# A change to a kernel

A Trainium2 kernel in raw Bass. Each change is traced through the code before it is run; then its result is given, and at the end why.

## The inputs

From the reference program:

~~~python
D_MODEL = 1024
BATCH = 1
SEQ = 2048
DEPTH = 1
CONV_WIDTH = 1024
CONV_KERNEL = 31
N_HEADS = 8
QK_NOPE_DIM = 128
QK_ROPE_DIM = 64
V_DIM = 128
Q_LORA_RANK = 256
KV_LORA_RANK = 256
ATTN_WIDTH = N_HEADS * V_DIM
ROPE_THETA = 10000.0
Q_BLOCK = 128
EPS = 1e-6
IN_SIZES = (
    CONV_WIDTH,
    CONV_WIDTH,
    CONV_WIDTH,
    Q_LORA_RANK,
    KV_LORA_RANK,
    QK_ROPE_DIM,
    ATTN_WIDTH,
    D_MODEL,
    D_MODEL,
)
IN_COLS = 3 * CONV_WIDTH + Q_LORA_RANK + KV_LORA_RANK + QK_ROPE_DIM + ATTN_WIDTH + 2 * D_MODEL
kernel_name = 'hybrid_conformer_mla_block'
_drawn_inputs = setup_inputs
def setup_inputs(seed: int = 0) -> dict:
    key = jax.random.key(seed)
    ks = jax.random.split(key, 24)
    f32 = jnp.float32
    def nrm(k, shape, fan_in, mult=1.0):
        return jax.random.normal(k, shape, f32) * (mult * fan_in ** -0.5)
    def gain(k, shape):
        return 1.0 + 0.02 * jax.random.normal(k, shape, f32)
    x = jax.random.normal(ks[0], (BATCH, SEQ, D_MODEL), f32)
    c = jax.random.normal(ks[1], (BATCH, D_MODEL), f32)
    offsets = jax.random.randint(ks[2], (BATCH, 1), 0, 2048, jnp.int32)
    positions = (offsets + jnp.arange(SEQ, dtype=jnp.int32)[None, :]).astype(jnp.int32)
    return {
        'x': x,
        'c': c,
        'positions': positions,
        'w_ada': nrm(ks[3], (DEPTH, D_MODEL, 3 * D_MODEL), D_MODEL, 0.5),
        'b_ada': 0.02 * jax.random.normal(ks[4], (DEPTH, 3 * D_MODEL), f32),
        'norm_w': gain(ks[5], (DEPTH, D_MODEL)),
        'w_in': nrm(ks[6], (DEPTH, D_MODEL, IN_COLS), D_MODEL),
        'conv_w': nrm(ks[7], (DEPTH, CONV_KERNEL, CONV_WIDTH), CONV_KERNEL),
        'conv_b': 0.02 * jax.random.normal(ks[8], (DEPTH, CONV_WIDTH), f32),
        'conv_ln_w': gain(ks[9], (DEPTH, CONV_WIDTH)),
        'conv_ln_b': 0.02 * jax.random.normal(ks[10], (DEPTH, CONV_WIDTH), f32),
        'w_conv_out': nrm(ks[11], (DEPTH, CONV_WIDTH, D_MODEL), CONV_WIDTH),
        'q_norm_w': gain(ks[12], (DEPTH, Q_LORA_RANK)),
        'w_uq': nrm(ks[13], (DEPTH, Q_LORA_RANK, N_HEADS * (QK_NOPE_DIM + QK_ROPE_DIM)), Q_LORA_RANK),
        'kv_norm_w': gain(ks[14], (DEPTH, KV_LORA_RANK)),
        'w_ukv': nrm(ks[15], (DEPTH, KV_LORA_RANK, N_HEADS * (QK_NOPE_DIM + V_DIM)), KV_LORA_RANK),
        'w_attn_out': nrm(ks[16], (DEPTH, ATTN_WIDTH, D_MODEL), ATTN_WIDTH),
        'w_out': nrm(ks[17], (DEPTH, D_MODEL, D_MODEL), D_MODEL),
        'final_norm_w': gain(ks[18], (D_MODEL,)),
    }
def setup_inputs(seed=0):
    import zlib
    import numpy as np
    out = dict(_drawn_inputs(seed))
    spreads = {}
    factors = {'b_ada': 8.0,
     'norm_w': 8.0,
     'conv_b': 28.959,
     'conv_ln_w': 39.264,
     'conv_ln_b': 39.882,
     'q_norm_w': 8.0,
     'w_uq': 5.661,
     'kv_norm_w': 8.0,
     'final_norm_w': 8.573}
    for name, (base, spread) in spreads.items():
        noise = np.random.default_rng([zlib.crc32(name.encode()), seed]).standard_normal(out[name].shape)
        drawn = base * np.exp(spread * noise) if base else spread * noise
        out[name] = __import__('jax').numpy.asarray(drawn.astype(out[name].dtype))
    for name, factor in factors.items():
        out[name] = (out[name] * factor).astype(out[name].dtype)
    return out
~~~

## The kernel

This version passes the check below. Parts that the changes do not touch are left out, as marked.

~~~python
from contextlib import ExitStack
import concourse.bass as bass
from concourse import mybir
ALU = mybir.AluOpType
ACT = mybir.ActivationFunctionType
AX = mybir.AxisListType
F32 = mybir.dt.float32
F32R = mybir.dt.float32r
BF16 = mybir.dt.bfloat16
I32 = mybir.dt.int32
P = 128
D = 1024
KT = D // P
S = 2048
TC = 512
NC_ = S // TC
TAPS = 31
H = 8
NOPE, ROPE, VD = 128, 64, 128
LAT = 256
LT = LAT // P
CONVW = 1024
C_VAL, C_GLU, C_AGATE = 0, CONVW, 2 * CONVW
C_CQ = 3 * CONVW
# ... lines 25 to 33 left out
R_C, R_NORM, R_BADA, R_CONVB, R_LNW, R_LNB, R_QN, R_KVN, R_END = 0, 8, 16, 40, 48, 56, 64, 66, 68
# ... lines 35 to 38 left out
class Kernel:
    def __init__(self, nc, ctx, ins, out):
        self.nc, self.out = nc, out
        self.x, self.c, self.positions, self.freqs = ins["x"], ins["c"], ins["positions"], ins["freqs"]
        self.w_ada, self.b_ada, self.norm_w, self.w_in = ins["w_ada"], ins["b_ada"], ins["norm_w"], ins["w_in"]
        self.conv_w, self.conv_b = ins["conv_w"], ins["conv_b"]
# ... lines 45 to 50 left out
        self.gate_dram = dram("gate_dram", [P, D], F32)
# ... lines 52 to 60 left out
        self.v_dram = dram("v_dram", [H * P, S // P, VD], F32)
        self.attn_dram = dram("attn_dram", [D, S], F32)
        self.yb_dram = dram("yb_dram", [D, S], F32)
        self.merged_dram = dram("merged_dram", [D, S], F32)
        sb = lambda n, s, d: ctx.enter_context(nc.sbuf_tensor(n, s, d))
        self.ident = sb("ident", [P, P], F32)
        self.ident16 = sb("ident16", [P, P], BF16)
        self.mask = sb("mask", [P, P], BF16)
        self.mean_mat = sb("mean_mat", [P, P], F32)
# ... lines 70 to 109 stand in the diff
        x_scaled = sem("x_scaled")
        x_turned = sem("x_turned")
        full_done = sem("full_done")
        hi_done = sem("hi_done")
        lo_done = sem("lo_done")
# ... lines 115 to 142 stand in the diff
                pool.memset(k.mask[:], 0.0).then_inc(consts, 1)
                pool.memset(k.mean_mat[:], 1.0 / D).then_inc(consts, 1)
                pool.memset(k.eps[:], EPS).then_inc(consts, 1)
                pool.wait_ge(consts, 4)
                pool.affine_select(out=k.ident[:], in_=k.ident[:], compare_op=ALU.not_equal, fill=1.0, base=0,
                                   pattern=[[-1, P]], channel_multiplier=1).then_inc(consts, 1)
                pool.affine_select(out=k.mask[:], in_=k.mask[:], compare_op=ALU.is_ge, fill=NEG, base=0,
# ... lines 150 to 194 stand in the diff
                                  ALU.add).then_inc(ada_vec, 1)
                dve.wait_ge(ada_vec, 2)
# ... lines 197 to 218 stand in the diff
                pe.wait_ge(params_in, 16 * (len(rows) + 1))
                pe.transpose(ps_par[:, 0:R_END], prm[:], k.ident[0:R_END, 0:R_END]).then_inc(params_t, 1)
                for t in range(KT):
# ... lines 222 to 255 stand in the diff
    PER = 6
    KINDS = ["glu", "val", "ga", "gb", "agate", "bgate"]
    COLS = {"glu": C_GLU, "val": C_VAL, "ga": C_GA, "gb": C_GB, "agate": C_AGATE, "bgate": C_BGATE}
    OUTS = {"ga": k.ga_dram, "gb": k.gb_dram, "agate": k.agate_dram, "bgate": k.bgate_dram}
    FUNC = {"glu": ACT.Sigmoid, "val": ACT.Copy, "ga": ACT.Sigmoid, "gb": ACT.Sigmoid,
            "agate": ACT.Silu, "bgate": ACT.Silu}
    PAD = TAPS - 1
    TWO_PI = 6.283185307179586
    C1 = 6.28125
    C2 = float(round((TWO_PI - C1) * 2.0 ** 20) / 2.0 ** 20)
    C3 = TWO_PI - C1 - C2
# ... lines 267 to 279 stand in the diff
        acc = sb("acc", [P, S], F32)
        sg = sb("sg", [P, S], F32)
        lat = sb("lat", [P, LT, S], F32)
# ... lines 283 to 289 left out
        sq = acc[:].rearrange("p (i t n) -> p i t n", i=2, t=LT)
        ps = ctx.enter_context(nc.psum_tensor("ps_proj", [P, 2 * NC_, TC], F32))
        raw_in = [sem(f"raw_in{i}") for i in range(2)]
# ... lines 293 to 295 left out
        chunk_out = sem("chunk_out")
# ... lines 297 to 308 left out
        mean_mm = sem("mean_mm")
        rooted = sem("rooted")
        inverted = sem("inverted")
        scaled = sem("lat_scaled")
# ... lines 313 to 319 stand in the diff
                    sp.dma_start(raw[slot][:, :, to:to + n], w_in[:, :, C_KPE + at:C_KPE + at + n]).then_inc(raw_in[slot], 16)
            else:
                sp.dma_start(raw[slot][:], w_in[:, :, col:min(col + D + P, k.w_in.shape[2])][:, :, bass.ds(step, P)]).then_inc(raw_in[slot], 16)
        PRE_RAW = [2 + 3, 2]
        def raw_count(i, q):
            return 16 * (PRE_RAW[(PRE + q) % 2] + q // 2 + 1) + i * (16 * PER // 2)
        with nc.Block() as block:
# ... lines 327 to 334 stand in the diff
                    sp.wait_ge(chunk_out, q_chunks + NC_)
                    sp.dma_start(dst, lat[:, LT - 1, :]).then_inc(stored, 16)
                for t in range(PRE):
                    sp.wait_ge(lo_made, t + 1)
                    if t + 2 < PRE:
                        tile_weights(sp, t % 2, pre_cols[t + 2], swap=(t + 2 == PRE - 1))
                    else:
                        q = t + 2 - PRE
                        tile_weights(sp, t % 2, COLS[KINDS[q]])
# ... lines 344 to 377 left out
            def _(act):
# ... lines 379 to 395 left out
                for t in range(PRE):
                    for c in range(NC_):
                        x = lat[:, :, c * TC:(c + 1) * TC]
                        if t in (LT, 2 * LT):
                            n = (t // LT - 1) * NC_ + c
                            act.wait_ge(mean_mm, n + 1)
                            act.activation(sq[:, n % 2, 1, :], ps[:, NC_ + c, :], ACT.Sqrt, scale=D / LAT,
                                           bias=k.eps[:]).then_inc(rooted, 1)
# ... lines 404 to 428 left out
                with act.Fori(0, H) as i:
                    n_stored = 0
                    for q, kind in enumerate(KINDS):
                        bank = (PRE + q) % 2 * NC_
                        for c in range(NC_):
# ... lines 434 to 446 left out
                            act.activation(dst, ps[:, bank + c, :], FUNC[kind]).then_inc(chunk_out, 1)
# ... lines 448 to 452 left out
            def _(pool):
                pool.memset(halfpi[:], TWO_PI / 4).then_inc(filled, 1)
                pool.memset(u[:, 0:PAD], 0.0).then_inc(filled, 1)
                pool.wait_ge(filled, 2)
                pool.sem_inc(glu_used, 1)
                def split_lo(n_made, slot):
# ... lines 459 to 468 stand in the diff
                            pool.wait_ge(chunk_out, i * (PER * NC_) + (PRE + 2) * NC_)
                            pool.tensor_tensor(u[:, PAD:], u[:, PAD:], sg[:], ALU.mult).then_inc(glu_used, 1)
                        split_lo(i * PER + (PRE + q + 3), (PRE + q) % 2)
            @block.vector
            def _(dve):
                dve.wait_ge(pos_in, 32)
                cs = ang[0:ROPE, :]
                for n, angle in enumerate([
                        lambda: dve.tensor_copy(ang, kpe.bitcast(I32)),
                        lambda: dve.tensor_scalar(ang, ang, freqs[:, 0:1], None, ALU.mult),
# ... lines 479 to 488 left out
                def sum_squares(n):
                    dve.wait_ge(squared, n + 1)
                    dve.tensor_tensor(sq[:, n % 2, 0, :], sq[:, n % 2, 0, :], sq[:, n % 2, 1, :],
                                      ALU.add).then_inc(summed, 1)
                def normalise(n):
                    a, c = divmod(n, NC_)
                    root = sq[:, n % 2, 1, :]
                    x = lat[:, :, c * TC:(c + 1) * TC]
                    dve.wait_ge(rooted, n + 1)
                    dve.reciprocal(root, root).then_inc(inverted, 1)
                    dve.wait_ge(inverted, n + 1)
                    for t in range(LT):
                        ins = dve.scalar_tensor_tensor(x[:, t, :], x[:, t, :], k.prm_t[:, NORM[a] + t:NORM[a] + t + 1],
                                                       root, ALU.mult, ALU.mult)
# ... lines 503 to 515 stand in the diff
                dve.tensor_tensor(kpe[0:ROPE, :], kpe[0:ROPE, :], ang[0:ROPE, :], ALU.mult).then_inc(kpe_step, 1)
                dve.wait_ge(kpe_step, 2)
                dve.tensor_tensor(kpe[0:ROPE, :], kpe[0:ROPE, :], turns[0:ROPE, :], ALU.add).then_inc(kpe_step, 1)
                for c in range(2):
                    dve.wait_ge(part_hi_done, 2 * NC_ + c + 1)
                    dve.tensor_tensor(part_lo[0:ROPE].rearrange("p t n -> p (t n)"),
                                      kpe[0:ROPE, c * KPE_HALF:(c + 1) * KPE_HALF],
                                      part_hi[0:ROPE].rearrange("p t n -> p (t n)").bitcast(F32),
                                      ALU.subtract).then_inc(part_lo_done, 1)
                dve.sem_inc(conv_done, 1)
                dve.sem_inc(conv_out, 16)
                with dve.Fori(0, H) as i:
                    dve.wait_ge(glu_used, i + 2)
                    dve.wait_ge(conv_out, i * 16 + 16)
                    tap = lambda n: k.taps_t[:, bass.ds(i * TAPS + n, 1)]
                    dve.tensor_scalar(acc[:], u[:, 0:S], tap(0), k.prm_t[:, bass.ds(i + R_CONVB, 1)],
                                      ALU.mult, ALU.add).then_inc(conv_tap, 1)
                    for n in range(1, TAPS):
                        dve.wait_ge(conv_tap, i * (TAPS - 1) + n)
                        ins = dve.scalar_tensor_tensor(acc[:], u[:, n:n + S], tap(n), acc[:],
                                                       ALU.mult, ALU.add)
# ... lines 537 to 551 stand in the diff
                        for t in range(KT):
                            mm = split3(pe, out, w_hi[slot][:, t, :], w_lo[slot][:, t, :],
                                        k.h_hi[:, t, c * TC:(c + 1) * TC], k.h_lo[:, t, c * TC:(c + 1) * TC],
                                        t == 0, t == KT - 1)
# ... lines 556 to 563 stand in the diff
def value_phase(k):
    nc = k.nc
    V_BANKS = 8
    SLOTS = 3
    QB = TC // P
    HALVES = H * VD // TC
    HH = TC // VD
    TT = S // P
    with ExitStack() as ctx:
# ... lines 573 to 578 stand in the diff
        ps = ctx.enter_context(nc.psum_tensor("ps_v", [P, V_BANKS, TC], F32))
        raw_in = [sem(f"wv_in{i}") for i in range(HALVES)]
        ckv_in = [sem(f"ckv_in{c}") for c in range(NC_)]
        next_in = sem("next_in")
        w_hi_made, w_lo_made = sem("wv_hi_made"), sem("wv_lo_made")
        v_mm = sem("v_mm")
# ... lines 585 to 590 stand in the diff
            for j in range(TT):
                eng.wait_ge(v_mm, j * HALVES + half + 1)
                if j >= SLOTS:
                    eng.wait_ge(v_out[j % SLOTS], 16 * (j // SLOTS))
                copy(v[j % SLOTS][:, half * TC:(half + 1) * TC],
                     ps[:, (j * HALVES + half) % V_BANKS, :]).then_inc(v_done[half], 1)
        with nc.Block() as block:
            @block.sync
            def _(sp):
# ... lines 600 to 603 left out
                for half in range(HALVES):
                    for t in range(LT):
                        sp.dma_start(raw[half][:, t, :].rearrange("p (h n) -> p h n", n=VD),
                                     w[:, t, half * HH:(half + 1) * HH]).then_inc(raw_in[half], 16)
                    latents(half)
                for c in range(HALVES, NC_):
                    latents(c)
                n_next = 0
# ... lines 612 to 617 stand in the diff
                        sp.wait_ge(v_done[half], j + 1)
                    sp.dma_start(v_rows[j], v[j % SLOTS][:].rearrange("p (h n) -> p h n",
# ... lines 620 to 627 left out
                    if j == 4:
                        n_next += load(k.kr_hi2[0:ROPE].bitcast(F32), k.kr_dram[0])
# ... lines 630 to 639 stand in the diff
                    for half in range(HALVES):
# ... lines 641 to 646 stand in the diff
                        for t in range(LT):
                            mm = split3(pe, ps[:, m % V_BANKS, :], k.ckv_hi[:, t, q], k.ckv_lo[:, t, q],
                                        w_hi[half][:, t, :], w_lo[half][:, t, :], t == 0, t == LT - 1)
                        mm.then_inc(v_mm, 1)
            @block.scalar
            def _(act):
                for half in range(HALVES):
                    act.wait_ge(raw_in[half], 16 * LT)
                    act.activation(w_hi[half][:], raw[half][:], ACT.Copy).then_inc(w_hi_made, 1)
                copy_half(act, lambda to, src: act.activation(to, src, ACT.Copy), 0)
                act.wait_ge(head_in, 16 * 4)
# ... lines 658 to 663 stand in the diff
                                      ALU.subtract).then_inc(w_lo_made, 1)
                copy_half(dve, lambda to, src: dve.tensor_copy(to, src), 1)
                dve.wait_ge(head_hi_made, 1)
                dve.tensor_tensor(k.wl[:], k.head_raw[:], k.wh[:].bitcast(F32), ALU.subtract)
def first_weights(k):
    w_uq = k.w_uq.rearrange("o (t p) n -> p (o t) n", p=P)
    w_ukv = k.w_ukv.rearrange("o (t p) n -> p (o t) n", p=P)
    half = ROPE // 2
    return [(k.head_raw[:, :, 0:QH], w_uq[:, :, 0:QH]),
            (k.head_raw[:, :, QH:QH + half], w_uq[:, :, NOPE + half:QH]),
            (k.head_raw[:, :, QH + half:QH + ROPE], w_uq[:, :, NOPE:NOPE + half]),
            (k.head_raw[:, :, 2 * P:3 * P], w_ukv[:, :, 0:NOPE])]
def attention_phase(k):
    nc = k.nc
    QB = TC // P
    ORDER = [0, 3, 1, 2]
    SCALE = float(NOPE + ROPE) ** -0.5
    RING = 5
# ... lines 682 to 757 left out
    with ExitStack() as ctx:
        sb = lambda n, s, d: ctx.enter_context(nc.sbuf_tensor(n, s, d))
        sem = lambda n: ctx.enter_context(nc.semaphore(n))
        qlat, raw, wh, wl = k.qlat, k.head_raw, k.wh, k.wl
# ... lines 762 to 776 left out
        ps = ctx.enter_context(nc.psum_tensor("ps_ring", [P, RING, TC], F32))
        ps_t = ctx.enter_context(nc.psum_tensor("ps_t", [P, 2, TC], F32))
        ps_o = ctx.enter_context(nc.psum_tensor("ps_o", [P, TC], F32))
        raw_in = sem("head_w_in")
# ... lines 781 to 812 left out
            def tile(self, n):
                return self.i * N_TILE + n
# ... lines 815 to 833 left out
        with nc.Block() as block:
            @block.sync
            def _(sp):
# ... lines 837 to 849 left out
                def gate(rows, g, n):
# ... lines 851 to 895 left out
            def _(pe):
# ... lines 897 to 904 left out
                def project(e, at, n, prol):
# ... lines 906 to 915 left out
                    if kind in ("QN", "QR"):
                        if kind == "QN":
                            pe.wait_ge(qlat_in[c % 2], (c // 2 + 1) * 16 if prol else at.i * 32 + (32 + (c // 2 + 1) * 16))
                        for t in range(LT):
                            mm = split3(pe, bank, wh[:, t, w], wl[:, t, w], qlat[c % 2][:, 0, t, :],
                                        qlat[c % 2][:, 1, t, :], t == 0, t == LT - 1)
                    else:
                        s = slice(c * TC, (c + 1) * TC)
                        for t in range(LT):
                            mm = split3(pe, bank, wh[:, t, w], wl[:, t, w], k.ckv_hi[:, t, s], k.ckv_lo[:, t, s],
                                        t == 0, t == LT - 1)
                    mm.then_inc(proj_mm, 1)
                def scores(at, s):
# ... lines 929 to 933 left out
                    for c in range(g + 1):
# ... lines 935 to 943 left out
                        mm = pe.matmul(out, qr[0:ROPE, q], k.kr_lo[:, ks], start=False, stop=(c < g))
                        if c == g:
                            mm = pe.matmul(out[:, b * P:(b + 1) * P], k.ident16[:], k.mask[:], start=False, stop=True)
                        mm.then_inc(scores_mm, 1)
                def turn(at, n):
                    g, j = TILES[n]
                    r = max(0, j - QB * g)
                    last_block = BLOCKS.index((g, QB - 1))
                    if j % QB == 0:
                        pe.wait_ge(normed, at.scores(chunk_no[last_block, j // QB] + 1))
                    pe.wait_ge(t_lo, at.tile(n - 1 + LO_CREDIT))
                    for b in range(r, QB):
                        x = (p_at(g, b) + j) * P
                        mm = pe.transpose(ps_t[:, n % 2, b * P:(b + 1) * P], prob[:, x:x + P], k.ident[:])
                    mm.then_inc(t_done, 1)
# ... lines 959 to 1152 left out
def output_phase(k):
    nc = k.nc
    N = NC_
    BANKS = 6
# ... lines 1157 to 1159 left out
    TT = S // P
    XS = 4
# ... lines 1162 to 1171 left out
    with ExitStack() as ctx:
        sb = lambda n, s, d: ctx.enter_context(nc.sbuf_tensor(n, s, d))
        sem = lambda n: ctx.enter_context(nc.semaphore(n))
        raw = [sb(f"o_raw{i}", [P, KT, P], F32) for i in range(2)]
# ... lines 1176 to 1185 left out
        ss = sb("o_ss", [P, TT], F32)
        ps = ctx.enter_context(nc.psum_tensor("o_ps", [P, BANKS, TC], F32))
        ps_m = ctx.enter_context(nc.psum_tensor("o_ps_m", [P, 2, TC], F32))
        gate_row, norm_row = (r[:].rearrange("p t n -> p (t n)") for r in raw)
        x = [ag[:, 2 * i:2 * i + 2, :].rearrange("p t n -> p (t n)") for i in range(XS)]
        res = [z[:, 2 * i:2 * i + 2, :].rearrange("p t n -> p (t n)") for i in range(XS)]
        rstd, sq = tot, tot[:].bitcast(BF16)
        raw_in = [sem(f"o_raw_in{i}") for i in range(2)]
# ... lines 1194 to 1199 left out
        mean_mm = sem("o_mean_mm")
# ... lines 1201 to 1203 left out
        rooted = sem("o_rooted")
# ... lines 1205 to 1207 left out
        hi_done, lo_done = sem("o_a_hi_done"), sem("o_a_lo_done")
# ... lines 1209 to 1212 left out
        x_in = [sem(f"o_x_in{i}") for i in range(XS)]
# ... lines 1214 to 1224 left out
        x_rows = k.x.rearrange("o (n p) d -> (o n) p d", p=P)
# ... lines 1226 to 1229 left out
        with nc.Block() as block:
            @block.sync
            def _(sp):
# ... lines 1233 to 1255 left out
                def load_x(i):
                    sp.dma_start(x[i % XS], x_rows[i]).then_inc(x_in[i % XS], 16)
# ... lines 1258 to 1321 left out
            def _(pe):
# ... lines 1323 to 1328 left out
                for u in range(U_END):
# ... lines 1330 to 1334 left out
                    for t in range(KT):
                        if m == 0:
                            pe.wait_ge(lo_done, n * KT + t + 1)
                        mm = split3(pe, ps[:, u % BANKS, :], w_hi[:, t, cols(m)], w_lo[:, t, cols(m)],
# ... lines 1339 to 1342 left out
                for f, (i, half) in enumerate(FINAL):
# ... lines 1344 to 1349 left out
                    for t in range(KT):
                        if i % PER == 0 and half == 0:
                            pe.wait_ge(lo_done, n * KT + t + 1)
                        mm = split3(pe, ps[:, u % BANKS, :], a_hi[n % 2][:, t, q], a_lo[n % 2][:, t, q],
# ... lines 1354 to 1356 left out
            def _(act):
# ... lines 1358 to 1371 left out
                def conv_operand(c):
# ... lines 1373 to 1381 left out
                    for t in range(KT):
                        act.wait_ge(scaled, 2 * j + t // HALF + 1)
                        act.activation(z[:, t, :], v[:, t, :], ACT.Silu, scale=k.prm_t[:, R_LNW + t:R_LNW + t + 1],
                                       bias=k.prm_t[:, R_LNB + t:R_LNB + t + 1]).then_inc(silu_done, 1)
# ... lines 1386 to 1400 left out
                for i in range(TT):
# ... lines 1402 to 1409 left out
                    act.activation(ss[:, i:i + 1], ss[:, i:i + 1], ACT.Sqrt, scale=1.0 / D,
                                   bias=k.eps[:]).then_inc(row_rooted, 1)
# ... lines 1412 to 1442 left out
            def _(dve):
# ... lines 1444 to 1501 left out
                for f, (i, half) in enumerate(FINAL):
# ... lines 1503 to 1507 left out
                    dve.tensor_tensor(res[i % XS][:, s], ps[:, u % BANKS, :], gate_row[:, s],
                                      ALU.mult).then_inc(bank_read, 1)
# ... lines 1510 to 1516 left out
def build(nc, ins, out, phases=PHASES):
    with ExitStack() as ctx:
        k = Kernel(nc, ctx, ins, out)
# ... lines 1520 to 1525 stand in the diff
                projection_phase(k)
        with ExitStack() as actx:
            k.ckv_hi = actx.enter_context(nc.sbuf_tensor("ckv_hi", [P, LT, S], F32R))
            k.ckv_lo = actx.enter_context(nc.sbuf_tensor("ckv_lo", [P, LT, S], F32R))
            k.kr_hi2 = actx.enter_context(nc.sbuf_tensor("kr_hi2", [P, S], F32R))
            k.kr_lo = actx.enter_context(nc.sbuf_tensor("kr_lo", [ROPE, S], F32R))
            k.trig = actx.enter_context(nc.sbuf_tensor("trig", [P, S], F32))
            k.qlat = [actx.enter_context(nc.sbuf_tensor(f"qlat{i}", [P, 2, LT, TC], F32R)) for i in range(2)]
            k.head_raw = actx.enter_context(nc.sbuf_tensor("head_raw", [P, LT, 3 * P], F32))
            k.wh = actx.enter_context(nc.sbuf_tensor("head_w_h", [P, LT, 3 * P], F32R))
            k.wl = actx.enter_context(nc.sbuf_tensor("head_w_l", [P, LT, 3 * P], F32R))
# ... lines 1537 to 1566 left out
~~~

## The check

Each version is built for the chip and then run in the instruction-level simulator with its race detector on. The run must end, and the outputs must be finite and agree with the reference within bounds. A version can fail by a data race, a semaphore race, a deadlock, NaN or inf, wrong values, a read of memory that it has not written, or a refusal by the build. The simulator fills memory that was never written with NaN and refuses most reads of bytes that still belong to an earlier tile.

## Change 1, to the kernel above

~~~diff
--- before.py
+++ after.py
@@ -70,40 +70,40 @@
         self.eps = sb("eps", [P, 1], F32)
         self.prm_t = sb("prm_t", [P, R_END], F32)
         self.taps_t = sb("taps_t", [P, KT * TAPS], F32)
+        self.cact = sb("cact", [P, KT], F32)
+        self.gate_col = sb("gate_col", [P, KT], F32)
 def setup_phase(k):
     nc = k.nc
+    WCOLS = 256
+    W_SLOTS, X_SLOTS, BANKS, FULLS = 4, 6, 6, 2
+    PIECES = 2 * D // WCOLS
+    QB = TC // P
+    TT = S // P
     with ExitStack() as ctx:
         sb = lambda n, s, d: ctx.enter_context(nc.sbuf_tensor(n, s, d))
         sem = lambda n: ctx.enter_context(nc.semaphore(n))
         prm = sb("prm", [R_END, P], F32)
-        rowbuf = sb("rowbuf", [P, D], F32)
-        taps = rowbuf[0:TAPS, :]
-        gate = rowbuf
-        wada = [sb(f"wada{i}", [P, KT, TC], F32) for i in range(2)]
-        xs = [sb(f"xs{i}", [P, 4, D], F32) for i in range(2)]
+        taps = sb("taps", [TAPS, D], F32)
+        wada = [sb(f"wada{i}", [P, KT, WCOLS], F32) for i in range(W_SLOTS)]
+        xs = [sb(f"xs{i}", [P, D], F32) for i in range(X_SLOTS)]
         sq = sb("sq", [P, D], BF16)
-        ss = sb("ss", [P, 16], F32)
-        full = [sb(f"full{i}", [P, TC], F32) for i in range(2)]
-        cact = sb("cact", [P, KT], F32)
+        ss = sb("ss", [P, TT], F32)
+        full = [sb(f"full{i}", [P, TC], F32) for i in range(FULLS)]
         shift = sb("shift", [P, KT], F32)
         gain = sb("gain", [P, KT], F32)
         ps_par = ctx.enter_context(nc.psum_tensor("ps_par", [P, 512], F32))
-        ps_ada = ctx.enter_context(nc.psum_tensor("ps_ada", [P, 16], F32))
-        ps_gate = ctx.enter_context(nc.psum_tensor("ps_gate", [P, 2, TC], F32))
-        ps_x = ctx.enter_context(nc.psum_tensor("ps_x", [P, 4, TC], F32))
+        ps_ada = ctx.enter_context(nc.psum_tensor("ps_ada", [P, 2 * KT], F32))
+        ps_x = ctx.enter_context(nc.psum_tensor("ps_x", [P, BANKS, TC], F32))
         params_in = sem("params_in")
-        wada_in = [sem(f"wada_in{i}") for i in range(2)]
-        x_in = [sem(f"x_in{i}") for i in range(2)]
-        brow_in = sem("brow_in")
+        wada_in = [sem(f"wada_in{i}") for i in range(W_SLOTS)]
+        x_in = [sem(f"x_in{i}") for i in range(X_SLOTS)]
+        first_in = sem("first_in")
         consts = sem("consts")
         params_t = sem("params_t")
         params_sb = sem("params_sb")
         cact_done = sem("cact_done")
         ada_mm = sem("ada_mm")
         ada_vec = sem("ada_vec")
-        gate_mm = sem("gate_mm")
-        gate_sb = sem("gate_sb")
-        gate_out = sem("gate_out")
         sums_done = sem("sums_done")
         root_done = sem("root_done")
         rstd_done = sem("rstd_done")
@@ -115,28 +115,36 @@
         rows = [(R_C, KT, k.c), (R_NORM, KT, k.norm_w), (R_BADA, 3 * KT, k.b_ada), (R_CONVB, KT, k.conv_b),
                 (R_LNW, KT, k.conv_ln_w), (R_LNB, KT, k.conv_ln_b), (R_QN, LT, k.q_norm_w), (R_KVN, LT, k.kv_norm_w)]
         w_ada = k.w_ada.rearrange("o (t p) n -> p (o t) n", p=P)
-        x_groups = k.x.rearrange("o (g j p) d -> (o g) p j d", p=P, j=4)
+        w_in = k.w_in.rearrange("o (t p) n -> p (o t) n", p=P)
+        x_rows = k.x.rearrange("o (i p) d -> (o i) p d", p=P)
         with nc.Block() as block:
             @block.sync
             def _(sp):
+                def ada(n):
+                    if n >= W_SLOTS:
+                        sp.wait_ge(ada_mm, n - W_SLOTS + 1)
+                    sp.dma_start(wada[n % W_SLOTS][:], w_ada[:, :, n * WCOLS:(n + 1) * WCOLS]).then_inc(
+                        wada_in[n % W_SLOTS], 16)
+                def load_x(i):
+                    if i >= X_SLOTS:
+                        sp.wait_ge(x_turned, KT * ((i - X_SLOTS) // QB + 1))
+                    sp.dma_start(xs[i % X_SLOTS][:], x_rows[i]).then_inc(x_in[i % X_SLOTS], 16)
                 for r, n, src in rows:
                     sp.dma_start(prm[r:r + n, :], src.rearrange("o (t p) -> (o t) p", p=P)).then_inc(params_in, 16)
-                sp.dma_start(taps, k.conv_w.rearrange("o t c -> (o t) c")).then_inc(params_in, 16)
-                for g in range(2):
-                    sp.dma_start(wada[g][:], w_ada[:, :, g * TC:(g + 1) * TC]).then_inc(wada_in[g], 16)
-                    sp.dma_start(xs[g][:], x_groups[g]).then_inc(x_in[g], 16)
-                for g in range(2, 6):
-                    sp.wait_ge(ada_mm if g < 6 else gate_mm, g - 1)
-                    sp.dma_start(wada[g % 2][:], w_ada[:, :, g * TC:(g + 1) * TC]).then_inc(wada_in[g % 2], 16)
-                    if g == 4:
-                        sp.wait_ge(params_t, 2)
-                        sp.dma_start(gate[:], k.b_ada[:, 2 * D:3 * D].to_broadcast([P, D])).then_inc(brow_in, 16)
-                for g in range(2, 4):
-                    sp.wait_ge(x_turned, KT * (g - 1))
-                    sp.dma_start(xs[g % 2][:], x_groups[g]).then_inc(x_in[g % 2], 16)
-                sp.wait_ge(gate_sb, 2)
-                sp.dma_start(k.gate_dram, gate[:]).then_inc(gate_out, 16)
-                sp.wait_ge(gate_out, 16)
+                sp.dma_start(taps[:], k.conv_w.rearrange("o t c -> (o t) c")).then_inc(params_in, 16)
+                for n in range(W_SLOTS):
+                    ada(n)
+                for i in range(QB):
+                    load_x(i)
+                for n in range(W_SLOTS, PIECES):
+                    ada(n)
+                for i in range(QB, X_SLOTS):
+                    load_x(i)
+                for i in range(2):
+                    sp.dma_start(k.raw[i][:], w_in[:, :, C_CQ + i * P:C_CQ + (i + 1) * P]).then_inc(first_in, 16)
+                for i in range(X_SLOTS, TT):
+                    load_x(i)
+                sp.wait_ge(first_in, 32)
             @block.gpsimd
             def _(pool):
                 pool.memset(k.ident[:], 0.0).then_inc(consts, 1)
@@ -150,45 +158,48 @@
                                    pattern=[[-1, P]], channel_multiplier=1).then_inc(consts, 1)
                 pool.wait_ge(consts, 6)
                 pool.tensor_copy(k.ident16[:], k.ident[:]).then_inc(consts, 1)
+                for i in range(TT):
+                    pool.wait_ge(rstd_done, i // QB + 1)
+                    pool.tensor_scalar(xs[i % X_SLOTS][:], xs[i % X_SLOTS][:], ss[:, i:i + 1], 1.0,
+                                       ALU.mult, ALU.mult).then_inc(x_scaled, 1)
             @block.scalar
             def _(act):
                 act.wait_ge(params_sb, 1)
-                act.activation(cact[:], k.prm_t[:, R_C:R_C + KT], ACT.Silu).then_inc(cact_done, 1)
-                for g in range(4):
-                    act.wait_ge(x_in[g % 2], 16 * (g // 2 + 1))
-                    for j in range(4):
-                        if g or j:
-                            act.wait_ge(sums_done, 4 * g + j)
-                        act.activation(sq[:], xs[g % 2][:, j, :], ACT.Square,
-                                       accum_out=ss[:, 4 * g + j:4 * g + j + 1]).then_inc(sums_done, 1)
-                    act.wait_ge(sums_done, 4 * g + 4)
-                    act.wait_ge(consts, 4)
-                    act.activation(ss[:, 4 * g:4 * g + 4], ss[:, 4 * g:4 * g + 4], ACT.Sqrt,
-                                   scale=1.0 / D, bias=k.eps[:]).then_inc(root_done, 1)
-                    if g == 0:
-                        act.wait_ge(ada_vec, 4)
+                act.activation(k.cact[:], k.prm_t[:, R_C:R_C + KT], ACT.Silu).then_inc(cact_done, 1)
+                def roots(g):
+                    for i in range(g * QB, (g + 1) * QB):
+                        act.wait_ge(x_in[i % X_SLOTS], 16 * (i // X_SLOTS + 1))
+                        if i:
+                            act.wait_ge(sums_done, i)
+                        act.activation(sq[:], xs[i % X_SLOTS][:], ACT.Square,
+                                       accum_out=ss[:, i:i + 1]).then_inc(sums_done, 1)
+                    s = ss[:, g * QB:(g + 1) * QB]
+                    act.wait_ge(sums_done, (g + 1) * QB)
+                    act.activation(s, s, ACT.Sqrt, scale=1.0 / D, bias=k.eps[:]).then_inc(root_done, 1)
+                act.wait_ge(consts, 4)
+                roots(0)
+                act.wait_ge(ada_vec, 4)
+                for g in range(NC_):
                     for t in range(KT):
                         n = g * KT + t
                         act.wait_ge(x_turned, n + 1)
-                        if n >= 2:
-                            act.wait_ge(lo_done, n - 1)
-                        act.activation(full[n % 2][:], ps_x[:, n % 4, :], ACT.Identity, scale=gain[:, t:t + 1],
-                                       bias=shift[:, t:t + 1]).then_inc(full_done, 1)
+                        if n >= FULLS:
+                            act.wait_ge(lo_done, n - FULLS + 1)
+                        act.activation(full[n % FULLS][:], ps_x[:, n % BANKS, :], ACT.Identity,
+                                       scale=gain[:, t:t + 1], bias=shift[:, t:t + 1]).then_inc(full_done, 1)
+                        if t == 3 and g + 1 < NC_:
+                            roots(g + 1)
             @block.vector
             def _(dve):
                 dve.wait_ge(params_t, 2)
                 dve.tensor_copy(k.prm_t[:], ps_par[:, 0:R_END]).then_inc(params_sb, 1)
-                dve.tensor_copy(k.taps_t[:],
-                                ps_par[:, P:P + KT * TAPS]).then_inc(params_sb, 1)
-                def scale_x(g):
+                dve.tensor_copy(k.taps_t[:], ps_par[:, P:P + KT * TAPS]).then_inc(params_sb, 1)
+                def invert(g):
+                    s = ss[:, g * QB:(g + 1) * QB]
                     dve.wait_ge(root_done, g + 1)
-                    dve.reciprocal(ss[:, 4 * g:4 * g + 4], ss[:, 4 * g:4 * g + 4]).then_inc(rstd_done, 1)
-                    dve.wait_ge(rstd_done, g + 1)
-                    for j in range(4):
-                        dve.tensor_scalar(xs[g % 2][:, j, :], xs[g % 2][:, j, :], ss[:, 4 * g + j:4 * g + j + 1],
-                                          None, ALU.mult).then_inc(x_scaled, 1)
-                scale_x(0)
-                dve.wait_ge(ada_mm, 4)
+                    dve.reciprocal(s, s).then_inc(rstd_done, 1)
+                invert(0)
+                dve.wait_ge(ada_mm, PIECES)
                 dve.tensor_tensor(shift[:], ps_ada[:, 0:KT], k.prm_t[:, R_BADA:R_BADA + KT],
                                   ALU.add).then_inc(ada_vec, 1)
                 dve.tensor_tensor(gain[:], ps_ada[:, KT:2 * KT], k.prm_t[:, R_BADA + KT:R_BADA + 2 * KT],
@@ -197,22 +208,16 @@
                 dve.tensor_scalar_add(gain[:], gain[:], 1.0).then_inc(ada_vec, 1)
                 dve.wait_ge(ada_vec, 3)
                 dve.tensor_tensor(gain[:], gain[:], k.prm_t[:, R_NORM:R_NORM + KT], ALU.mult).then_inc(ada_vec, 1)
-                for g in range(4):
-                    if g:
-                        scale_x(g)
+                for g in range(NC_):
                     for t in range(KT):
                         n = g * KT + t
                         hi, lo = (a[:, t, g * TC:(g + 1) * TC] for a in (k.h_hi, k.h_lo))
                         dve.wait_ge(full_done, n + 1)
-                        dve.tensor_copy(hi, full[n % 2][:]).then_inc(hi_done, 1)
+                        dve.tensor_copy(hi, full[n % FULLS][:]).then_inc(hi_done, 1)
                         dve.wait_ge(hi_done, n + 1)
-                        dve.tensor_tensor(lo, full[n % 2][:], hi.bitcast(F32), ALU.subtract).then_inc(lo_done, 1)
-                    if g == 1:
-                        dve.wait_ge(brow_in, 16)
-                        for m in range(2):
-                            dve.wait_ge(gate_mm, m + 1)
-                            dve.tensor_tensor(gate[:, m * TC:(m + 1) * TC], ps_gate[:, m, :],
-                                              gate[:, m * TC:(m + 1) * TC], ALU.add).then_inc(gate_sb, 1)
+                        dve.tensor_tensor(lo, full[n % FULLS][:], hi.bitcast(F32), ALU.subtract).then_inc(lo_done, 1)
+                        if t == 4 and g + 1 < NC_:
+                            invert(g + 1)
             @block.tensor
             def _(pe):
                 pe.wait_ge(consts, 6)
@@ -222,34 +227,27 @@
                     mm = pe.transpose(ps_par[:, P + t * TAPS:P + (t + 1) * TAPS], taps[:, t * P:(t + 1) * P],
                                       k.ident[0:TAPS, 0:TAPS])
                 mm.then_inc(params_t, 1)
-                def turn(g):
-                    pe.wait_ge(x_scaled, 4 * g + 4)
+                pe.wait_ge(cact_done, 1)
+                for n in range(PIECES):
+                    pe.wait_ge(wada_in[n % W_SLOTS], 16 * (n // W_SLOTS + 1))
+                    mm = ada_columns(pe, ps_ada[:, n * (WCOLS // P):(n + 1) * (WCOLS // P)], wada[n % W_SLOTS], k.cact)
+                    mm.then_inc(ada_mm, 1)
+                for g in range(NC_):
+                    pe.wait_ge(x_scaled, QB * (g + 1))
                     for t in range(KT):
                         n = g * KT + t
-                        if n >= 4:
-                            pe.wait_ge(full_done, n - 3)
-                        for j in range(4):
-                            mm = pe.transpose(ps_x[:, n % 4, j * P:(j + 1) * P],
-                                              xs[g % 2][:, j, t * P:(t + 1) * P], k.ident[:])
+                        if n >= BANKS:
+                            pe.wait_ge(full_done, n - BANKS + 1)
+                        for j in range(QB):
+                            mm = pe.transpose(ps_x[:, n % BANKS, j * P:(j + 1) * P],
+                                              xs[(g * QB + j) % X_SLOTS][:, t * P:(t + 1) * P], k.ident[:])
                         mm.then_inc(x_turned, 1)
-                pe.wait_ge(cact_done, 1)
-                for g in range(4):
-                    pe.wait_ge(wada_in[g % 2], 16 * (g // 2 + 1))
-                    for m in range(4):
-                        for t in range(KT):
-                            mm = pe.matmul(ps_ada[:, g * 4 + m:g * 4 + m + 1], wada[g % 2][:, t, m * P:(m + 1) * P],
-                                           cact[:, t:t + 1], start=(t == 0), stop=(t == KT - 1))
-                    mm.then_inc(ada_mm, 1)
-                turn(0)
-                turn(1)
-                for m in range(2):
-                    pe.wait_ge(wada_in[m], 48)
-                    for t in range(KT):
-                        mm = pe.matmul(ps_gate[:, m, :], cact[:, t:t + 1].to_broadcast([P, P]), wada[m][:, t, :],
-                                       start=(t == 0), stop=(t == KT - 1))
-                    mm.then_inc(gate_mm, 1)
-                turn(2)
-                turn(3)
+def ada_columns(pe, out, w, cact):
+    for m in range(w.shape[2] // P):
+        for t in range(KT):
+            mm = pe.matmul(out[:, m:m + 1], w[:, t, m * P:(m + 1) * P], cact[:, t:t + 1],
+                           start=(t == 0), stop=(t == KT - 1))
+    return mm
 def projection_phase(k):
     nc = k.nc
     PRE = 5
@@ -267,13 +265,15 @@
     MAGIC = 1.5 * 2.0 ** 23
     PI_BELOW = 3.1415925
     NORM = (R_QN, R_KVN)
+    GCOLS = 128
     LAT_TILES = 2 * LT
     N_ANGLE = 9
     KPE_HALF = 2 * TC
     with ExitStack() as ctx:
         sb = lambda n, s, d: ctx.enter_context(nc.sbuf_tensor(n, s, d))
         sem = lambda n: ctx.enter_context(nc.semaphore(n))
-        raw = [sb(f"raw{i}", [P, KT, P], F32) for i in range(2)]
+        raw = k.raw
+        wada = sb("wada_gate", [P, KT, GCOLS], F32)
         w_hi = [sb(f"w_hi{i}", [P, KT, P], F32R) for i in range(2)]
         w_lo = [sb(f"w_lo{i}", [P, KT, P], F32R) for i in range(2)]
         u = sb("u", [P, PAD + S], F32)
@@ -313,7 +313,13 @@
         part_hi_done, part_lo_done = sem("part_hi_done"), sem("part_lo_done")
         part_out = sem("part_out")
         kpe_step = sem("kpe_step")
+        wada_in = sem("wada_gate_in")
+        gate_mm = sem("gate_mm")
+        gate_read = sem("gate_read")
         w_in = k.w_in.rearrange("o (t p) n -> p (o t) n", p=P)
+        w_ada = k.w_ada.rearrange("o (t p) n -> p (o t) n", p=P)
+        def gate_bank(n):
+            return n // 2 % 2 * NC_ + n % 2
         def tile_weights(sp, slot, col, step=0, swap=False):
             if swap:
                 for to, at, n in ((0, 0, ROPE), (ROPE, ROPE // 2, ROPE // 2), (ROPE + ROPE // 2, 0, ROPE // 2)):
@@ -327,8 +333,8 @@
             @block.sync
             def _(sp):
                 pre_cols = [C_CQ, C_CQ + P, C_CKV, C_CKV + P, None]
-                tile_weights(sp, 0, pre_cols[0])
-                tile_weights(sp, 1, pre_cols[1])
+                sp.sem_inc(raw_in[0], 16)
+                sp.sem_inc(raw_in[1], 16)
                 sp.dma_start(kpe.bitcast(I32), k.positions.to_broadcast([P, S])).then_inc(pos_in, 16)
                 sp.dma_start(freqs[:], k.freqs).then_inc(pos_in, 16)
                 def store_tile(dst, q_chunks):
@@ -459,10 +465,18 @@
                     pool.wait_ge(hi_made, n_made)
                     pool.tensor_tensor(w_lo[slot][:], raw[slot][:], w_hi[slot][:].bitcast(F32),
                                        ALU.subtract).then_inc(lo_made, 1)
+                def gate_piece(n):
+                    if n:
+                        pool.wait_ge(gate_mm, n)
+                    pool.dma_start(wada[:], w_ada[:, :, 2 * D + n * GCOLS:2 * D + (n + 1) * GCOLS]).then_inc(wada_in, 16)
                 split_lo(1, 0)
                 split_lo(2, 1)
+                gate_piece(0)
                 for t in range(PRE):
                     split_lo(t + 3, t % 2)
+                    for n in (2 * t + 1, 2 * t + 2):
+                        if n < D // GCOLS:
+                            gate_piece(n)
                 with pool.Fori(0, H) as i:
                     for q, kind in enumerate(KINDS):
                         if kind == "ga":
@@ -503,13 +517,23 @@
                     ins.then_inc(scaled, 1)
                     dve.wait_ge(part_hi_done, n + 1)
                     dve.tensor_tensor(part_lo[:], x, part_hi[:].bitcast(F32), ALU.subtract).then_inc(part_lo_done, 1)
+                def gate_column(n):
+                    c = slice(n * (GCOLS // P), (n + 1) * (GCOLS // P))
+                    dve.wait_ge(gate_mm, n + 1)
+                    dve.tensor_tensor(k.gate_col[:, c], ps[:, gate_bank(n), 0:GCOLS // P],
+                                      k.prm_t[:, R_BADA + 2 * KT + c.start:R_BADA + 2 * KT + c.stop],
+                                      ALU.add).then_inc(gate_read, 1)
                 for a in range(2):
                     sum_squares(a * NC_)
+                    gate_column(4 * a)
                     sum_squares(a * NC_ + 1)
+                    gate_column(4 * a + 1)
                     for c in range(NC_):
                         normalise(a * NC_ + c)
                         if c + 2 < NC_:
                             sum_squares(a * NC_ + c + 2)
+                        if c % 2:
+                            gate_column(4 * a + 2 + c // 2)
                 dve.wait_ge(trig_done, 2)
                 dve.wait_ge(chunk_out, PRE * NC_)
                 dve.tensor_tensor(turns[0:ROPE, :], kpe[ROPE:P, :], ang[ROPE:P, :], ALU.mult).then_inc(kpe_step, 1)
@@ -537,15 +561,24 @@
                         ins.then_inc(conv_tap if n < TAPS - 1 else conv_done, 1)
             @block.tensor
             def _(pe):
-                def tile(slot, lo_need, free_need, means=None, roots=None):
+                def tile(slot, lo_need, free_need, means=None, roots=None, gate=None):
                     pe.wait_ge(lo_made, lo_need)
                     for c in range(NC_):
+                        if gate is not None and c % 2:
+                            n = 2 * gate + c // 2
+                            pe.wait_ge(wada_in, 16 * (n + 1))
+                            pe.wait_ge(chunk_out, (gate + 1) * NC_)
+                            if means is not None:
+                                pe.wait_ge(rooted, means + c // 2 + 1)
+                            ada_columns(pe, ps[:, gate_bank(n), 0:GCOLS // P], wada, k.cact).then_inc(gate_mm, 1)
                         if means is not None:
                             pe.wait_ge(summed, means + c + 1)
                             pe.matmul(ps[:, NC_ + c, :], k.mean_mat[:], sq[:, (means + c) % 2, 0, :],
                                       start=True, stop=True).then_inc(mean_mm, 1)
                         if roots is not None:
                             pe.wait_ge(rooted, roots + c + 1)
+                        if gate and c < 2:
+                            pe.wait_ge(gate_read, 2 * (gate - 1) + c + 1)
                         if free_need is not None:
                             pe.wait_ge(chunk_out, free_need + c + 1)
                         out = ps[:, slot * NC_ + c, :]
@@ -556,8 +589,10 @@
                         mm.then_inc(chunk_mm, 1)
                 for t in range(PRE):
                     tile(t % 2, t + 1, (t - 2) * NC_ if t >= 2 else None,
-                         (t // LT - 1) * NC_ if t in (LT, 2 * LT) else None, 0 if t == LT + 1 else None)
+                         (t // LT - 1) * NC_ if t in (LT, 2 * LT) else None, 0 if t == LT + 1 else None,
+                         t - 1 if t else None)
                 pe.wait_ge(rooted, 2 * NC_)
+                pe.wait_ge(gate_read, D // GCOLS)
                 with pe.Fori(0, H) as i:
                     for q in range(PER):
                         tile((PRE + q) % 2, i * PER + (PRE + q + 1), i * (PER * NC_) + (PRE + q - 2) * NC_)
@@ -573,6 +608,8 @@
         sb = lambda n, s, d: ctx.enter_context(nc.sbuf_tensor(n, s, d))
         sem = lambda n: ctx.enter_context(nc.semaphore(n))
         raw = [sb(f"wv_raw{i}", [P, LT, TC], F32) for i in range(HALVES)]
+        diag = sb("gate_diag", [P, KT, P], F32)
+        gate_row = sb("gate_row", [P, D], F32)
         w_hi = [sb(f"wv_hi{i}", [P, LT, TC], F32R) for i in range(HALVES)]
         w_lo = [sb(f"wv_lo{i}", [P, LT, TC], F32R) for i in range(HALVES)]
         v = [sb(f"v_st{i}", [P, H * VD], F32) for i in range(SLOTS)]
@@ -585,6 +622,7 @@
         v_done = [sem(f"v_done{half}") for half in range(HALVES)]
         head_in = sem("head_w_first_in")
         head_hi_made = sem("head_w_first_hi")
+        diag_made, gate_mm, gate_sb, gate_out = sem("diag_made"), sem("gate_row_mm"), sem("gate_row_sb"), sem("gate_row_out")
         v_out = [sem(f"v_out{i}") for i in range(SLOTS)]
         w = k.w_ukv.rearrange("o (t p) (h n) -> p (o t) h n", p=P, n=KVH)[:, :, :, NOPE:]
         def copy_half(eng, copy, half):
@@ -612,6 +650,8 @@
                 def load(to, src):
                     sp.dma_start(to, src).then_inc(next_in, 16)
                     return 1
+                sp.wait_ge(gate_sb, 2)
+                sp.dma_start(k.gate_dram, gate_row[:]).then_inc(gate_out, 16)
                 v_rows = k.v_dram.rearrange("(h p) j n -> j p h n", p=P)
                 for j in range(TT):
                     for half in range(HALVES):
@@ -630,10 +670,15 @@
                         n_next += load(k.kr_hi2[ROPE:P].bitcast(F32), k.kr_dram[0])
                         n_next += load(k.kr_lo[:].bitcast(F32), k.kr_dram[1])
                 sp.wait_ge(next_in, 16 * n_next)
+                sp.wait_ge(gate_out, 16)
                 for s in range(SLOTS):
                     sp.wait_ge(v_out[s], 16 * len(range(s, TT, SLOTS)))
             @block.tensor
             def _(pe):
+                for t in range(KT):
+                    pe.wait_ge(diag_made, t + 1)
+                    pe.matmul(ps[:, V_BANKS - 2 + t // 4, t % 4 * P:(t % 4 + 1) * P], k.mean_mat[:], diag[:, t, :],
+                              start=True, stop=True).then_inc(gate_mm, 1)
                 for j in range(TT):
                     if j % QB == 0:
                         pe.wait_ge(ckv_in[j // QB], 32)
@@ -641,6 +686,8 @@
                         m = j * HALVES + half
                         if j == 0:
                             pe.wait_ge(w_lo_made, half + 1)
+                        if m == V_BANKS - 2:
+                            pe.wait_ge(gate_sb, 2)
                         if m >= V_BANKS:
                             pe.wait_ge(v_done[half], j - V_BANKS // HALVES + 1)
                         q = slice(j * P, (j + 1) * P)
@@ -658,6 +705,13 @@
                 act.activation(k.wh[:], k.head_raw[:], ACT.Copy).then_inc(head_hi_made, 1)
             @block.vector
             def _(dve):
+                for t in range(KT):
+                    dve.tensor_scalar(diag[:, t, :], k.ident[:], k.gate_col[:, t:t + 1], float(D),
+                                      ALU.mult, ALU.mult).then_inc(diag_made, 1)
+                for half in range(2):
+                    dve.wait_ge(gate_mm, 4 * (half + 1))
+                    dve.tensor_copy(gate_row[:, half * TC:(half + 1) * TC],
+                                    ps[:, V_BANKS - 2 + half, :]).then_inc(gate_sb, 1)
                 for half in range(HALVES):
                     dve.wait_ge(w_hi_made, half + 1)
                     dve.tensor_tensor(w_lo[half][:], raw[half][:], w_hi[half][:].bitcast(F32),
@@ -1520,6 +1574,7 @@
         with ExitStack() as hctx:
             k.h_hi = hctx.enter_context(nc.sbuf_tensor("h_hi", [P, KT, S], F32R))
             k.h_lo = hctx.enter_context(nc.sbuf_tensor("h_lo", [P, KT, S], F32R))
+            k.raw = [hctx.enter_context(nc.sbuf_tensor(f"raw{i}", [P, KT, P], F32)) for i in range(2)]
             if "setup" in phases:
                 setup_phase(k)
             if "proj" in phases:
~~~

### Trace

1. Inventory of the diff.
 - Kernel: adds `cact` and `gate_col`.
 - Setup buffers: `taps`, four `wada` slots of 256 columns, six `xs` slots, `ps_x` with 6 banks; `ps_gate` and the brow and gate semaphores go.
 - Setup SP: `ada`, `load_x`, and preload of `k.raw` under `first_in`.
 - Setup Pool: scales `xs`. ACT: `roots(g)`. DVE: `invert(g)`. PE: eight pieces, then turns.
 - Projection: shared `k.raw`, `wada_gate`, `wada_in`, `gate_mm`, `gate_read`, `gate_bank`, `sem_inc` on `raw_in`, Pool DMAs, `gate_column`, gate matmuls in `tile`.
 - Value: `diag`, `gate_row`, banks 6 and 7, four semaphores, store of `gate_dram`.
 - Build: `k.raw` lives beside `h_hi` and `h_lo`.

2. Setup space. h is 131072 and raw 8192. The constants are 512+256+256+512+4+272+992+32+32 = 2868. Locals are 512+4096+32768+24576+2048+64+4096+32+32 = 68224. The total is 210356 bytes. The Trainium skill, on SBUF, gives about 208 KiB usable, so about 2,400 remain. The old sum was 131072+2804+76448 = 210324, so growth is 32 bytes. PSUM is 1+1+6 = 8 banks, the same count as 1+1+2+4 before.

3. Weight slots in setup. `PIECES` = 8. `ada(4)` waits `ada_mm` 1 and `ada(7)` waits 4, each the last reader of its slot. PE waits 16 for n=0..3 and 32 for n=4..7. Output columns are 2n and 2n+1, through 15. DVE reads `ps_ada` only after `ada_mm` 8. That count also depends on `cact_done` and hence `params_sb`, so DVE's read of `prm_t` follows its own write.

4. Could six x slots and groups of four deadlock? ACT issues `roots(1)` after n=3, needing rows 6 and 7; their loads wait `x_turned` 8. PE at n=7 waits `full_done` 2, and ACT has made 4. DVE supplies `lo_done` for those because `invert(1)` comes after n=4. `roots(2)` needs rows 10 and 11, at `x_turned` 16; PE at n=15 needs `full_done` 10 and ACT has 12. `roots(3)` needs 24; n=23 needs 18 and ACT has 20. ACT does n=4 after `roots(1)`, so DVE's order agrees. No cycle.

5. Who else touches the x slots? Pool scales row i after `rstd_done` i//4+1, hence after the Square read it. PE waits `x_scaled` 4(g+1). Row 12 overwrites slot 0 after `x_turned` 16, which covers row 6. `x_in` thresholds 16, 32, 48 match one load each. Pool's scalar is the SBUF column `ss[:, i:i+1]` and it touches no PSUM. `sq` reuse is ordered by `sums_done` i. `eps` is covered by `consts` 4, since the later Pool increments all come behind the wait for 4.

6. `full` and `ps_x`: n reuses a full slot after `lo_done` n-1, the release of n-2. PE at n=6 waits `full_done` 1, the release of bank 0. At n=31 it waits 26, the release by n=25. Both hold.

7. `k.raw` handoff: the DMAs take columns C_CQ and C_CQ+P, exactly the first two `pre_cols`. SP waits `first_in` 32 before the block ends. `sp.sem_inc(raw_in[i], 16)` replaces one load each, so totals 5 and 2 in `PRE_RAW` stand. Can a later increment meet the first wait? The next load into slot 0 waits `lo_made` 1, which follows `hi_made` 1 and therefore the consumer of 16. The Trainium skill, on DMA, asks for a semaphore at zero before its first DMA; here it holds 16. Thresholds stay ordered and every DMA adds its whole 16, so no count goes astray.

8. Projection space: visible tensors sum to 131072+2868+24576 (raw, w_hi, w_lo)+8312+16384 (acc, sg)+16384 (lat)+4096 = 203692. Lines 283 to 289 are left out. If `part_hi` and `part_lo` are separate 4096-byte buffers, the sum is 211884, leaving about 900 for small constants. The exact total cannot be formed, so no refusal is shown.

9. Gate banks: n=0..7 map to 0,1,4,5,0,1,4,5. In tile 1 (banks 4-7), n=0 waits `chunk_out` 4, freeing banks 0-3. Tile 2 writes bank 0 after `gate_read` 1 and bank 1 after 2. In tile 2, n=2 uses bank 4, where mean 0 was written: it waits `chunk_out` 8 and `rooted` 1. n=3 uses bank 5 after `rooted` 2. Tile 3 waits `gate_read` 3 and 4 for banks 4 and 5. Tile 4 waits 5 and 6; its n=6 and n=7 wait `rooted` 5 and 6. The loop's first tile, in banks 4-7, follows `gate_read` 8. No two engines share a bank here unordered.

10. Could the gate waits form a cycle? Pool issues piece 0, then `split_lo(3)`, pieces 1 and 2, `split_lo(4)`, pieces 3 and 4, and so on. Piece 1 serves tile 1 c=3 and needs `hi_made` 3. Piece 3 serves tile 2 c=3 and needs `hi_made` 4. ACT's exact placement of the hi copies is left out; slot 1 is released by tile 1, and nothing printed ties that copy to the end of tile 2. DVE order is sum 0, column 0, sum 1, column 1, normalise 0, sum 2, normalise 1, sum 3, column 2, normalise 2, normalise 3, column 3. PE tile 2 c=1 issues gate 2 before needing sum 1's mean; c=3 issues gate 3 after `rooted` 2. Column 2 needs gate 2, already issued; column 3 needs gate 3, with sum 3 already past. Pass two repeats this with 4..7. No printed cycle.

11. The single `wada_gate` slot: piece n waits `gate_mm` n, and PE waits `wada_in` 16(n+1). Only one DMA is in flight, so no partial counts mix. Piece 7 starts at column 2D+896 and ends at 3D. Bias columns are `prm_t` 32..39, the gate part of b_ada. All eight `gate_col` columns are written.

12. Value phase: `diag` holds gate·1024 on the diagonal and `mean_mat` is 1/1024, so each output row carries gate[t·128+n]. Blocks 0-3 fill bank 6, 4-7 bank 7. A `start=True` clears bits and keeps earlier data, as the Trainium skill on PSUM says. DVE copies bank 6 after `gate_mm` 4 while PE writes only bank 7. Main matmul m=6 waits `gate_sb` 2 before reusing the banks, and m=7 follows. SP stores after `gate_sb` 2 and waits `gate_out` 16, so output's read sees it. DVE does this work before the w_lo work PE needs next, hence no cycle. Locals grow by 8192 in a phase with h released.

13. Forecast: no fault follows from the printed lines. The riskiest new access is gate piece 2 landing in mean bank 4, closed by `pe.wait_ge(rooted, means + c // 2 + 1)`. What remains is projection space and ACT's left-out order. A pass is expected.

Verdict before the run: it passes the check (chance of passing: 88 in 100).

### Result

The version passed the check.

## Why change 1 passed

A near version failed with a data race:

~~~text
PsumBankConflict: PSUM bank conflict (core 0): PE WRITE(ps_proj) and the earlier Activation READ(ps_proj) both use PSUM bank 4, partitions 0-31, and nothing orders them: the earlier instruction is Activation instruction #70 and engine PE is only synchronized with Activation instructions through #68.
Prior Instruction I-956 : ACT Activation wait:S[mean_mm]>=1 out=[dt.float32@acc_set+512:[[2048, 128], [1, 512]]] in=[dt.float32@ps_proj_set+2048:[[4096, 128], [1, 512]], dt.float32@eps_set:[[1, 128], [1, 1]], 4, 0] func=ActivationFunctionType.Sqrt  update:S[rooted]++1
[cut]
~~~

From that version to this one:

~~~diff
--- before.py
+++ after.py
@@ -569,4 +569,6 @@
                             pe.wait_ge(wada_in, 16 * (n + 1))
                             pe.wait_ge(chunk_out, (gate + 1) * NC_)
+                            if means is not None:
+                                pe.wait_ge(rooted, means + c // 2 + 1)
                             ada_columns(pe, ps[:, gate_bank(n), 0:GCOLS // P], wada, k.cact).then_inc(gate_mm, 1)
                         if means is not None:
~~~

`gate_bank(2)` is `2 // 2 % 2 * NC_ + 2 % 2` = 4, and mean 0 also goes to bank 4. In PE tile 2, c=0 issues that mean matmul and c=1 issues gate piece 2 into the same bank. ACT's Sqrt reads bank 4 in between. The passing line `pe.wait_ge(rooted, means + c // 2 + 1)` holds PE until `rooted` is 1, the Sqrt's own increment. At c=3 it waits for 2 before piece 3 enters bank 5. With `means` = 4, tile 4 waits for 5 and 6.

The near version lacks only this wait. Its message names the pair: a PE write and Activation #70, a Sqrt waiting on `mean_mm` 1, reading `ps_proj_set+2048` (4 × 512, so bank 4) and raising `rooted`. `chunk_out` 8 does not help, because it counts tile 1's chunks; the message has PE synchronized only through #68. The message does not say which PE write it was; piece 2 is the likely one.

The rule comes from the message, and the Trainium skill on PSUM agrees: two engines on one bank and quadrant must be ordered, or the chip raises a collision when both access it at once. On a chip this is not run.

The trace in hindsight. The forecast was right. Step 9 decided it: it mapped n=0..7 to banks 0,1,4,5,0,1,4,5 and closed pieces 2, 3, 6 and 7 with `rooted` 1, 2, 5 and 6, which match the code. Step 13 named the very access that the near version leaves unguarded. Step 8 left the projection space open because tensors are left out, and its 211884 is conditional. Step 10 left ACT's order open. The pass settles both doubts for the build and the simulator: the kernel fits, and no cycle arises.

To carry over. When new matmuls borrow PSUM banks that hold short-lived results which another engine reads, compute the bank of each new write and find a wait that covers that reader's completion, since a wait on an earlier user of the bank does not cover it.
